# A change to a kernel

A Trainium2 kernel in raw Bass. Each change is traced through the code before it is run; then its result is given, and at the end why.

## The inputs

From the reference program:

~~~python
D_MODEL = 1024
BATCH = 1
SEQ = 512
DEPTH = 1
MEM_LEN = 256
ROPE_THETA = 500000.0
EPS = 1e-6
NEG = -1e30
Q_BLOCK = 128
N_BRANCH = 3
BRANCH_WIDTH = 512
A_HEADS = 8
A_HEAD_DIM = 64
A_ROT = A_HEAD_DIM // 4
IDX_HEADS = 8
IDX_DIM = 64
IDX_ROT = IDX_DIM // 4
TOPK_MAX = 256
B_HEADS = 8
B_NOPE = 64
B_ROPE = 32
B_VDIM = 64
B_QK = B_NOPE + B_ROPE
B_Q_RANK = 384
B_KV_RANK = 256
M_HEADS = 4
M_HEAD_DIM = 128
SPLITS = (
    A_HEADS * A_HEAD_DIM,
    A_HEADS * A_HEAD_DIM,
    A_HEADS * A_HEAD_DIM,
    IDX_HEADS * IDX_DIM,
    IDX_DIM,
    IDX_HEADS,
    BRANCH_WIDTH,
    B_Q_RANK,
    B_KV_RANK,
    B_ROPE,
    BRANCH_WIDTH,
    M_HEADS * M_HEAD_DIM,
    BRANCH_WIDTH,
    N_BRANCH * D_MODEL,
)
D_IN = (4 * A_HEADS * A_HEAD_DIM + IDX_DIM + IDX_HEADS + BRANCH_WIDTH
        + B_Q_RANK + B_KV_RANK + B_ROPE + BRANCH_WIDTH
        + M_HEADS * M_HEAD_DIM + BRANCH_WIDTH + N_BRANCH * D_MODEL)
POOL_WINDOWS = (2, 4, 8, 16)
N_HEADS = 16
def setup_inputs(seed=0):
    out = dict(first_inputs(seed))
    for name, value in second_inputs(seed + 1).items():
        if name != "x":
            out[name + "_2"] = value
    return out
def setup_inputs(seed=0):
    import zlib
    import numpy as np
    out = dict(_drawn_inputs(seed))
    spreads = {}
    factors = {'g_norm': 8.0,
     'g_qn_a': 8.0,
     'g_kn_a': 8.0,
     'g_cq': 8.0,
     'g_ckv': 8.0,
     'g_qn_b': 8.0,
     'g_kn_b': 8.0,
     'g_mem': 8.0,
     'g_qn_m': 8.0,
     'g_kn_m': 8.0,
     'pe_k_2': 64.0,
     'pe_v_2': 30.28,
     'norm_mix_2': 8.0,
     'w_in_2': 5.917,
     'w_pool_2': 6.052,
     'pool_scale_2': 8.0,
     'w_ck1_2': 8.0,
     'w_ck2_2': 8.0,
     'w_cv1_2': 8.0,
     'w_cv2_2': 8.0,
     'w_proj_pool_2': 6.054,
     'w_proj_nsa_2': 8.0,
     'w_out_2': 5.795,
     'norm_mlp_2': 64.0,
     'w_ff1_2': 8.0,
     'w_ff2_2': 8.0}
    for name, (base, spread) in spreads.items():
        noise = np.random.default_rng([zlib.crc32(name.encode()), seed]).standard_normal(out[name].shape)
        drawn = base * np.exp(spread * noise) if base else spread * noise
        out[name] = __import__('jax').numpy.asarray(drawn.astype(out[name].dtype))
    for name, factor in factors.items():
        out[name] = (out[name] * factor).astype(out[name].dtype)
    return out
~~~

## The kernel

This version passes the check below. Parts that the changes do not touch are left out, as marked.

~~~python
from contextlib import ExitStack
import itertools
import numpy as np
import concourse.bass as bass
from concourse import mybir
ALU = mybir.AluOpType
ACT = mybir.ActivationFunctionType
AX = mybir.AxisListType
F32 = mybir.dt.float32
F32R = mybir.dt.float32r
I32 = mybir.dt.int32
P = 128
S = 512
TT = S // P
D = 1024
KT = D // P
# ... lines 17 to 27 left out
GATED, MERGED, XRES = 512, 1536, 3816
# ... lines 29 to 54 left out
IN1_FEATURES = (5, 7, 9)
IN1_TWICE = 1
# ... lines 57 to 63 stand in the diff
ITEMS = (1, 6, 7, 5, 4, 2, 3)
ITEMS_D, ITEMS_P = (6, 1, 7, 5, 4), (2, 3)
# ... lines 66 to 120 left out
def strips_emptied(who, through):
    return sum(who == g for g in STRIPS[:through + 1])
def at(i, count):
    if isinstance(i, int):
        return count(i)
    step = count(2) - count(1)
    return i * step + (count(1) - step)
def wait(eng, sem, value):
    if not isinstance(value, int) or value > 0:
        eng.wait_ge(sem, value)
# ... lines 131 to 164 left out
def two_block_kernel(
# ... lines 166 to 169 left out
    with ExitStack() as ctx:
# ... lines 171 to 174 left out
        def place(name, shape, dt=F32, where=None):
            n = int(np.prod(shape[1:]))
            if where is None:
                where = top[0]
                top[0] += -(-n // 8) * 8
                assert top[0] <= SIZE, (name, top[0])
            return nc.alloc_sbuf_tensor_at(name, shape, dt, offset=base + 4 * where)
        proj = place("proj", [P, TT, GATES])
        projr = place("projr", [P, TT, GATES], F32R, where=0)
        xt_hi = place("xt_hi", [P, KT, S], F32R)
        xt_lo = place("xt_lo", [P, KT, S], F32R)
# ... lines 186 to 189 left out
        E = top[0]
# ... lines 191 to 229 left out
        item_hi, item_lo = {}, {}
# ... lines 231 to 242 left out
        part_sums = [place(f"part_sum{k}", [P, 2, S], where=E - 4096 + 1024 * k) for k in range(3)]
# ... lines 244 to 277 left out
        for name, src, w in (("qb", g_qn_b[0:1, 64:96], 0), ("kb", g_kn_b[0:1, 64:96], 32),
                             ("qa", g_qn_a[0:1, 0:16], 64), ("ka", g_kn_a[0:1, 0:16], 80)):
# ... lines 280 to 286 stand in the diff
        wc2 = place("wc2", [P, 2, 2, 64], where=A + 320)
        hid_t = place("hid_t", [P, 2, P], where=A + 576)
# ... lines 289 to 294 left out
        r_cols = place("r_cols", [P, TT, P], where=top[0])
        r_rows = place("r_rows", [P, S], where=top[0])
        ang = place("ang", [P, 4, TT, 24])
        cos1 = place("cos1", [P, TT, 24])
        sin1 = place("sin1", [P, TT, 24])
# ... lines 300 to 305 stand in the diff
        half = place("half", [P, 8])
        m8 = place("m8", [P, 8])
# ... lines 308 to 319 left out
        queries2 = [queries, [projr[:, h // 2, XRES + S * (h % 2):XRES + S * (h % 2) + S] for h in range(HEADS)]]
        keys2 = [[[k_parts[:, kind, part, :] for part in range(2)] for kind in range(2)],
                 [[projr[:, 2 * kind + part, U2:U2 + S] for part in range(2)] for kind in range(2)]]
        index_keys = [ix_k[:, part, :] for part in range(2)]
        ys_a = (beside[:, :, 32:544], beside[:, :, 544:1056])
        x1_d = nc.dram_tensor("x1_d", (S, D), F32, kind="Internal").ap()
        bank = [ctx.enter_context(nc.psum_tensor(f"bank{i}", [P, 512], F32)) for i in range(8)]
        VEC = dict(norm=0, mem=8, qb=16, kb=17, qa=18, ka=19, qm=20, km=21,
                   mix=22, mlp=30, pool=38, cq=42, ckv=45, pek=47, pev=63)
        names = (
            "x_in", "x_in1", "x_in2", "x_rest", "norm_in", "gains_in", "ident_in", "mem_in", "cst_in", "late_in", "vec_in", "pos_in", "row_in", "xres_in", "spilled", "w1_in", "wc2_in", "w1v_in",
# ... lines 331 to 343 stand in the diff
        landed_lo = [ctx.enter_context(nc.semaphore(f"landed_lo{i}")) for i in range(RING)]
        landed = [ctx.enter_context(nc.semaphore(f"landed{i}")) for i in range(RING)]
        UNITS, PASSES = [], []
        STAGE_UNITS, STAGE_PASSES = {}, {}
        def add_pass(stage, units, **empty):
            STAGE_UNITS.setdefault(stage, [len(UNITS), 0])
            STAGE_PASSES.setdefault(stage, [len(PASSES), 0])
            for j, u in enumerate(units):
                UNITS.append(dict(dict(start=True, stop=True, gate=None, k_lo=None), **u,
# ... lines 353 to 390 left out
        def nsa_unit(g, pair, i, kind, odd):
            h = 2 * pair + odd
            u = dict(q=queries2[g][h][:, i * P:(i + 1) * P], scale=64 ** -0.5, stop=kind == 2,
# ... lines 394 to 400 stand in the diff
        for g in range(2):
            for pair in range(HEADS // 2):
                add_pass("n", [nsa_unit(g, pair, i, kind, odd)
                               for kind in (1, 2) for i in LARGE_SMALL for odd in range(2)],
# ... lines 405 to 519 left out
            sp.wait_ge(sem["half_set"], 1)
# ... lines 521 to 584 left out
                        sp.wait_ge(sem["emptied_d"], strips_emptied("D", STRIP_OUT1 - 3))
# ... lines 586 to 601 left out
                        sp.wait_ge(sem["x_added"], 8)
# ... lines 603 to 624 left out
                        sp.wait_ge(sem["product_done"], f * 7 + (PRODUCTS.index(RAW_FREE[name]) - 6))
# ... lines 626 to 629 left out
            sp.wait_ge(sem["xt_hi"], 24)
            sp.wait_ge(sem["xt_lo"], 24)
# ... lines 632 to 649 left out
            pool.memset(vec_b[0:6, :], 1.0).then_inc(sem["half_set"], 1)
            pool.wait_ge(sem["half_set"], 1)
            pool.memset(half[:], -0.5).then_inc(sem["half_set"], 1)
            pool.wait_ge(sem["half_set"], 2)
            pows = [0]
            def inv_sqrt(n):
                pool.wait_ge(sem["stat_ready"], pows[0] + 1)
                pool.tensor_tensor(rstd[:, 0:n], stat[:, 0:n], half[:, 0:n], ALU.pow).then_inc(sem["pow_done"], 1)
# ... lines 658 to 700 left out
                pool.wait_ge(sem["stat_ready"], pows[0] + 1)
                pool.tensor_tensor(rstd_x[:, c:c + n], stat[:, first:first + n], half[:, 0:n], ALU.pow)\
                    .then_inc(sem["pow_done"], 1)
# ... lines 704 to 716 left out
                pool.wait_ge(sem["emptied_a"], strips_emptied("A", IN1_AT[IN1_FEATURES[n]]))
# ... lines 718 to 769 left out
                pool.wait_ge(sem["item_lo"], at(i, lambda j: 5 * t(j) + 5))
                for m in ITEMS_P:
                    pool.wait_ge(sem["item_hi"], at(i, lambda j: 7 * t(j) + ITEMS.index(m) + 1))
                    pool.tensor_tensor(item_lo[m][:], quarter[item_of[m]][:], item_hi[m][:].bitcast(F32), ALU.subtract)\
                        .then_inc(sem["item_lo_p"], 1)
# ... lines 775 to 784 left out
                pool.wait_ge(sem["stat_of"], t + 1)
                pool.tensor_tensor(rstd[:, t:t + 1], stat[:, t:t + 1], half[:, 0:1], ALU.pow).then_inc(sem["pow_of"], 1)
        @block.tensor
        def _(pe):
# ... lines 789 to 803 left out
            def transposes(pieces):
                def work(b):
                    o = 0
                    for src, k, m in pieces:
                        ins = pe.transpose(b[0:m, o:o + k], src, ident[0:k, 0:k])
                        o += k
                    return ins
                return work
# ... lines 812 to 824 left out
                    pe.wait_ge(sem["emptied_a" if who == "A" else "emptied_d"],
                               at(i, lambda j: strips_emptied(who, strip(j) - 2)))
# ... lines 827 to 885 left out
                    pe.wait_ge(sem["x_added"], 8 * (r - 1) + 4 * (k // 4) + 4)
                transposes([(proj[:, t, XRES + P * k:XRES + P * k + P], P, P) for t in range(TT)])(bank[k if r else k % 4])\
                    .then_inc(sem["x_turned"], 1)
# ... lines 889 to 928 left out
            def raw_parts(r):
                def before(kt):
# ... lines 931 to 934 left out
                    pe.wait_ge(sem["xt_hi"], ready)
                    pe.wait_ge(sem["xt_lo"], ready)
                    if r == 0 and kt in (2, 3):
# ... lines 938 to 946 stand in the diff
                o = bank[b][:, c:c + w["k"].shape[-1]]
                ins = pe.matmul(o, w["q"], w["k"], start=True, stop=w["k_lo"] is None)
                if w["k_lo"] is not None:
                    ins = pe.matmul(o, w["q"], w["k_lo"], start=False, stop=True)
# ... lines 951 to 973 left out
            def strip_left(n):
                pe.wait_ge(sem["emptied_a"], strips_emptied("A", n))
            def strip_scaled(n):
                pe.wait_ge(sem["emptied_d"], strips_emptied("D", n))
# ... lines 978 to 996 left out
                    pe.wait_ge(sem["r1_spread"], 1)
# ... lines 998 to 1049 left out
                    pe.wait_ge(sem["xt_hi"], k + 1)
                    term(xt_hi, w_hi, k, k == 0)
                    pe.wait_ge(sem["xt_lo"], k + 1)
# ... lines 1053 to 1178 left out
                        pe.wait_ge(sem["gate_half"], half_no)
# ... lines 1180 to 1182 left out
                    pe.wait_ge(sem["gate_half"], half_no)
# ... lines 1184 to 1206 left out
                    pe.wait_ge(sem["gate_half"], half_no + 1)
# ... lines 1208 to 1275 left out
                    pe.wait_ge(sem["emptied_a"], strips_emptied("A", STRIP_IN2 + 1))
# ... lines 1277 to 1281 left out
                    pe.wait_ge(sem["emptied_a"], strips_emptied("A", STRIP_IN2 + 2))
                    pe.wait_ge(sem["r_spread"], 1)
                    group("rb", 0, transposes([(r_cols[:, t, :], P, P) for t in range(TT)]))
            def hidden(b):
                for lp in range(16):
                    c = W1C + 256 * (lp % 4)
                    pe.matmul(b[0:64, 0:256], flat[0][:, lp, :], proj[:, lp // 4, c:c + 256], start=lp == 0, stop=lp == 15,
                              skip_group_check=True)
                    ins = pe.matmul(b[64:P, 0:256], flat[1][:, lp, :], w1v[:, lp, :], start=lp == 0, stop=lp == 15,
                                    skip_group_check=True)
                return ins
            def hidden_layers(kt):
                if kt == 3:
                    pe.wait_ge(sem["emptied_a"], strips_emptied("A", STRIP_IN2 + 3))
# ... lines 1296 to 1310 left out
                    pe.wait_ge(sem["emptied_a"], strips_emptied("A", STRIP_IN2 + 4))
# ... lines 1312 to 1347 left out
                    pe.wait_ge(sem["emptied_a"], strips_emptied("A", STRIP_IN2 + 5))
# ... lines 1349 to 1356 left out
                    pe.wait_ge(sem["emptied_d"], strips_emptied("D", STRIP_M2))
# ... lines 1358 to 1420 left out
            def last_strip(s, p0):
# ... lines 1422 to 1424 left out
                h_hi, h_lo = h_last
                for t in range(TT):
# ... lines 1427 to 1433 left out
                    ins.then_inc(sem["tile_done"], 1)
            def product(m, banks, first):
# ... lines 1436 to 1443 left out
                ins.then_inc(sem["product_done"], 1)
            def seven_products(i, parity, t):
                def taken(n):
                    pe.wait_ge(sem["product_added"], at(i, lambda j: 7 * t(j) + n))
                pe.wait_ge(sem["h_hi"], at(i, lambda j: 3 * t(j) + 3))
                pe.wait_ge(sem["h_lo"], at(i, lambda j: 3 * t(j) + 3))
                two, one, three = 4 * parity, 4 * parity + 2, 4 - 4 * parity
                for m in PRODUCTS:
                    n = ITEMS.index(m)
                    pe.wait_ge(sem["item_hi"], at(i, lambda j: 7 * t(j) + n + 1))
                    if m in ITEMS_P:
                        pe.wait_ge(sem["item_lo_p"], at(i, lambda j: 2 * t(j) + ITEMS_P.index(m) + 1))
                    else:
                        pe.wait_ge(sem["item_lo"], at(i, lambda j: 5 * t(j) + ITEMS_D.index(m) + 1))
# ... lines 1458 to 1463 left out
                    elif m == 7:
# ... lines 1465 to 1471 stand in the diff
                        product(4, two, False)
# ... lines 1473 to 1478 left out
            def ff_step(i, parity, t):
                if not isinstance(i, int):
                    pe.wait_ge(sem["product_added"], at(i, lambda j: 7 * t(j) - 1))
                ff_up(i, lambda j: STRIP_FF + 1 + t(j), lambda j: PAIR_FF + 4 + 4 * t(j))
# ... lines 1483 to 1489 stand in the diff
                ff_step(i, 0, lambda j: 2 * j)
            def last_rows(kt):
                if kt % 2 == 0:
                    pe.wait_ge(sem["h_hi"], 22 + kt // 2)
                    pe.wait_ge(sem["h_lo"], 22 + kt // 2)
            pe.wait_ge(sem["product_added"], 48)
            strip(0, lambda j: STRIP_LAST, lambda j: PAIR_LAST, 2, h_last, S, False, before=last_rows)
            pe.wait_ge(sem["product_added"], 49)
            last_strip(STRIP_LAST + 1, PAIR_LAST + 2)
        @block.scalar
        def _(act):
# ... lines 1501 to 1516 left out
            def strip_wait(i, s):
                act.wait_ge(sem["pair_used"], at(i, lambda j: strip_end(s(j))))
                sx = s(i if isinstance(i, int) else 1)
                return bank[strip_banks(sx)]
            def turned_hi(r, k, v, pair=None):
                act.wait_ge(sem["x_turned"], 8 * r + k + 1)
                if r:
                    act.wait_ge(sem["pair_used"], pair + 10)
                act.mul(xt_hi[:, k, :], bank[k if r else k % 4][:], vec[:, v + k:v + k + 1]).then_inc(sem["xt_hi"], 1)
            def row_squares(t, src, c, before):
                wait(act, sem["squares"], before)
                act.activation(junk[:, D:2 * D], src, ACT.Square, accum_out=stat[:, c:c + 1]).then_inc(sem["squares"], 1)
            def empty_in1(j):
                banks = strip_wait(0, lambda _: IN1_AT[j])
# ... lines 1531 to 1533 left out
                ins.then_inc(sem["emptied_a"], 1)
            def empty_mem(b):
                banks = strip_wait(0, lambda _: MEM_AT[b])
                for t in range(2):
                    ins = act.mul(kvm[:, t, S * b:S * b + S], banks[t][:], rstd_x[:, 4 + t:5 + t])
                ins.then_inc(sem["emptied_a"], 1)
            def gate1_tanh(s, g):
                act.wait_ge(sem["emptied_d"], strips_emptied("D", s))
                act.activation(g, g, ACT.Tanh, scale=0.5).then_inc(sem["gate1_tanh"], 1)
# ... lines 1543 to 1550 left out
                act.activation(parts[2 * k][0:64], b[0:64, :], ACT.Copy).then_inc(sem["first_half_hi"], 1)
# ... lines 1552 to 1570 left out
            def gate_tanh(n, c):
# ... lines 1572 to 1580 left out
                ins.then_inc(sem["sq_made"], 1)
            def rank_squares():
                act.wait_ge(sem["emptied_a"], strips_emptied("A", IN1_AT[6]))
# ... lines 1584 to 1586 left out
                                       accum_out=stat2[:, 8 + 4 * n + t:9 + 4 * n + t]).then_inc(sem["cq_squares"], 1)
            def roots(k, src, n):
                act.wait_ge(sem["mean_made"], k + 1)
                act.activation(rstd[:, 0:n], src[:, 0:n], ACT.Sqrt).then_inc(sem["root_made"], 1)
# ... lines 1591 to 1613 left out
            act.wait_ge(sem["sin_in"], 1)
            act.activation(sin1[:], ang[:, 1], ACT.Sin).then_inc(sem["sin_out"], 1)
            act.activation(cos1[:], ang[:, 1], ACT.Sin, scale=0.5).then_inc(sem["sin_out"], 1)
            in1_hi(6)
            act.wait_ge(sem["pow_done"], 1)
# ... lines 1619 to 1631 left out
            act.wait_ge(sem["pow_done"], 2)
# ... lines 1633 to 1666 left out
            act.wait_ge(sem["emptied_a"], strips_emptied("A", MEM_AT[0]))
            act.wait_ge(sem["ix_acc"], 24)
            act.activation(sq_km[:], kvm[:, :, 0:S], ACT.Square).then_inc(sem["sq_made"], 1)
# ... lines 1670 to 1673 left out
            act.wait_ge(sem["emptied_a"], strips_emptied("A", IN1_AT[4]))
# ... lines 1675 to 1692 left out
            act.wait_ge(sem["cq_squares"], 8)
            empty_in1(8)
            act.wait_ge(sem["emptied_a"], strips_emptied("A", IN1_AT[8]))
            act.activation(sq_m[:], proj[:, :, QM:QM + S], ACT.Square).then_inc(sem["sq_made"], 1)
# ... lines 1697 to 1793 left out
                ins.then_inc(sem["emptied_a"], 1)
                act.wait_ge(sem["emptied_a"], strips_emptied("A", STRIP_UQ + 2 * b))
                act.activation(sq_q[:], proj[:, :, QB + 384 * b:QB + 384 * b + 384], ACT.Square).then_inc(sem["b_squares"], 1)
# ... lines 1797 to 1800 left out
                ins.then_inc(sem["emptied_a"], 1)
                act.wait_ge(sem["emptied_a"], strips_emptied("A", STRIP_UKV + 2 * b))
                act.activation(sq_k[:].rearrange("p t (h d) -> p t h d", h=4),
                               proj[:, :, KVB + S * b:KVB + S * b + S].rearrange("p t (h d) -> p t h d", h=4)[:, :, :, 0:64],
                               ACT.Square).then_inc(sem["b_squares"], 1)
# ... lines 1806 to 1838 left out
                    act.wait_ge(sem["emptied_d"], strips_emptied("D", STRIP_MERGE + 3))
# ... lines 1840 to 1896 left out
            def squares(n, b, scratch):
                act.wait_ge(sem["squares"], 3 + 8 * n + 4 * b)
                for k, t in enumerate(OUT_TILES if n < 2 else range(TT)):
                    act.wait_ge(sem["x_added"], 8 * n + 4 * b + k + 1)
                    act.activation(scratch(t), proj[:, t, XRES + S * b:XRES + S * b + S], ACT.Square,
                                   accum_out=stat[:, 4 * b + t:4 * b + t + 1]).then_inc(sem["squares"], 1)
# ... lines 1903 to 2032 left out
            for half_ in range(2):
                ins = act.activation(yn_hi[:, 4 * half_:4 * half_ + 4, :], yn[:, :, S * half_:S * half_ + S], ACT.Copy)
# ... lines 2035 to 2045 left out
            act.wait_ge(sem["pair_used"], strip_end(STRIP_OUT2 - 3))
# ... lines 2047 to 2065 stand in the diff
                    if name in ("b11", "b21", "b22"):
                        act.wait_ge(sem[{"b11": "quarter_in0", "b21": "quarter_in2", "b22": "quarter_in3"}[name]],
                                    at(i, lambda j: 16 * t(j) + 16))
                    else:
                        act.wait_ge(sem["t_made"], at(i, lambda j: 4 * t(j) + ("t1", "b12", "t2", "t4").index(name) + 1))
                    act.activation(item_hi[m][:], quarter[name][:], ACT.Copy).then_inc(sem["item_hi"], 1)
# ... lines 2072 to 2085 stand in the diff
            squares(2, 0, relu_tile)
            def second_half(t):
                act.wait_ge(sem["y_gained"], t + 1)
                act.wait_ge(sem["pow_of"], t + 1)
                act.mul(proj[:, t, S:2 * S], proj[:, t, S:2 * S], rstd[:, t:t + 1]).then_inc(sem["x_out_a"], 1)
                if t < 2:
                    act.wait_ge(sem["first_gained"], (2, 3)[t])
                    act.mul(proj[:, t, 0:S], proj[:, t, 0:S], rstd[:, t:t + 1]).then_inc(sem["x_out_f"], 1)
                act.wait_ge(sem["x_out_a"], t + 1)
                act.dma_start(out[0, t * P:(t + 1) * P, S:2 * S], proj[:, t, S:2 * S]).then_inc(sem["stored"], 16)
            act.wait_ge(sem["squares"], 3 + 16 + 4)
            for t in range(TT):
                for k in range(2):
                    act.wait_ge(sem["x_added"], 20 + 2 * t + k + 1)
                    c = XRES + S + 256 * k
                    act.activation(proj[:, t, D + 256 * k:D + 256 * k + 256], proj[:, t, c:c + 256], ACT.Square,
                                   accum_out=stat[:, 4 + 4 * k + t:5 + 4 * k + t]).then_inc(sem["squares"], 1)
# ... lines 2103 to 2106 left out
        def _(dve):
            steps = [0]
            def step(ins):
                steps[0] += 1
                ins.then_inc(sem["dve_step"], 1)
                dve.wait_ge(sem["dve_step"], steps[0])
# ... lines 2113 to 2115 left out
            def strip_wait(i, s):
                dve.wait_ge(sem["pair_used"], at(i, lambda j: strip_end(s(j))))
                sx = s(i if isinstance(i, int) else 1)
                return bank[strip_banks(sx)]
# ... lines 2120 to 2130 left out
            def over_rms(k, src, n):
                dve.wait_ge(sem["root_made"], k + 1)
# ... lines 2133 to 2479 left out
            def weigh(strip, first, gated, merged, tiles=(2, 3, 0, 1), final=False):
# ... lines 2481 to 2484 left out
                else:
                    banks = strip_wait(0, lambda j: strip)
                if strip < STRIP_M2:
                    dve.wait_ge(sem["gate1_tanh"], 2 * ((strip - STRIP_MERGE) // 4) + b + 1)
                else:
                    k, b_ = divmod(strip - STRIP_M2 - 2, 4)
                    dve.wait_ge(sem["gate_tanh"], 2 * k + b_ + 1)
# ... lines 2492 to 2495 left out
                if tiles[-1] != 1:
                    ins.then_inc(sem["gate_half"], 1)
                    return
                ins.then_inc(sem["emptied_d"], 1)
                dve.wait_ge(sem["emptied_d"], strips_emptied("D", strip))
# ... lines 2501 to 2508 left out
                dve.sem_inc(sem["gated"], 1)
            def merged_lo(c, n, b):
                for t in (2 * b, 2 * b + 1):
                    dve.wait_ge(sem["mhi"], 4 * n + t + 1)
                    src = mix2[:, 2 * t:2 * t + 2, :] if n else proj[:, t, c:c + D].rearrange("p (a n) -> p a n", a=2)
                    dve.scalar_tensor_tensor(
                        xt_lo[:, 2 * t:2 * t + 2, :], src, 0.5,
                        xt_hi[:, 2 * t:2 * t + 2, :].bitcast(F32), ALU.mult, ALU.subtract).then_inc(sem["mlo"], 1)
            def add_strip(i, s, half_of):
                banks = strip_wait(i, s)
                for t in range(TT):
                    v = proj[:, t, XRES + S * half_of:XRES + S * half_of + S]
                    ins = dve.tensor_tensor(v, v, banks[t][:], ALU.add)
                ins.then_inc(sem["emptied_d"], 1)
            def residual(n, s, b):
# ... lines 2524 to 2530 stand in the diff
                four = lambda m0, tok: (mix2[:, m0:m0 + 4, tok:tok + 256].rearrange("p (a b) n -> p a b n", a=2) if n else
# ... lines 2532 to 2535 left out
                if part == 0:
# ... lines 2537 to 2541 left out
                dve.tensor_tensor(s1, a21, a22, ALU.add).then_inc(sem["row_sums"], 1)
# ... lines 2543 to 2552 left out
            def add_out(n, s, m):
                i = OUT_PRODUCTS.index(m)
                dve.wait_ge(sem["pair_used"], strip_end(s - 1) + 2 * i + 2)
                wait(dve, sem["out_added"], 7 * n + i)
# ... lines 2557 to 2561 left out
                if m in (6, 2, 5, 3):
                    dve.wait_ge(sem["out_added"], 7 * n + i + 1)
                    dve.sem_inc(sem["x_added"], 2)
                if m in (2, 3):
                    dve.sem_inc(sem["emptied_d"], 1)
            def add_and_turn(n, s, v):
# ... lines 2568 to 2575 left out
                dve.wait_ge(sem["squares"], 3 + 8 * n + 8)
                step(dve.tensor_tensor(stat[:, 0:4], stat[:, 0:4], stat[:, 4:8], ALU.add))
                dve.tensor_scalar(stat[:, 0:4], stat[:, 0:4], 1.0 / D, EPS, ALU.mult, ALU.add)\
                   .then_inc(sem["stat_ready"], 1)
                powers[0] += 1
# ... lines 2581 to 2587 stand in the diff
                dve.wait_ge(sem[f"chunk_in{CHUNK_BUFFER[c]}"], 32 * chunk_uses(c))
                dve.tensor_tensor(b11, b12, b11, ALU.subtract).then_inc(sem["chunk_summed"], 1)
# ... lines 2590 to 2622 left out
            def in2_emptied(j):
                dve.wait_ge(sem["emptied_a"], strips_emptied("A", STRIP_IN2 + j))
# ... lines 2625 to 2684 left out
            dve.sem_inc(sem["q_ready"], 1)
            def scale_gates(n, b):
                banks = strip_wait(0, lambda j: STRIP_M2 + 4 * n + b)
# ... lines 2688 to 2690 left out
                ins.then_inc(sem["emptied_d"], 1)
# ... lines 2692 to 2723 left out
                sum_rows(1, b)
            dve.wait_ge(sem["xres_in"], 32)
# ... lines 2726 to 2744 stand in the diff
                dve.wait_ge(sem["h_hi"], at(i, lambda j: 3 * t(j) + 2))
                dve.tensor_tensor(a22_lo[:], a22, a22_hi[:].bitcast(F32), ALU.subtract).then_inc(sem["h_lo"], 1)
                dve.wait_ge(sem["h_hi"], at(i, lambda j: 3 * t(j) + 3))
                dve.tensor_tensor(s_lo[:], h_sums[:], s_hi[:].bitcast(F32), ALU.subtract).then_inc(sem["h_lo"], 1)
            def add_product(i, t, m, banks):
                dve.wait_ge(sem["product_done"], at(i, lambda j: 7 * t(j) + PRODUCTS.index(m) + 1))
                for u in range(2):
                    o = {2: proj[:, u, XRES:XRES + S], 3: proj[:, u, XRES + S:XRES + D],
# ... lines 2753 to 2759 stand in the diff
                        ins = dve.tensor_tensor(part_sums[z][:, u, :], part_sums[z][:, u, :], bank[banks + u][:], ALU.add)
                ins.then_inc(sem["product_added"], 1)
            def weight_sums(i, t):
                t1, t2, t4 = quarter["t1"][:], quarter["t2"][:], quarter["t4"][:]
                b11, b12, b21, b22 = (quarter[n][:] for n in ("b11", "b12", "b21", "b22"))
                dve.wait_ge(sem["quarter_in0"], at(i, lambda j: 16 * t(j) + 16))
                dve.wait_ge(sem["quarter_in1"], at(i, lambda j: 16 * t(j) + 16))
                dve.tensor_tensor(t1, b12, b11, ALU.subtract).then_inc(sem["t_made"], 1)
                dve.wait_ge(sem["quarter_in3"], at(i, lambda j: 16 * t(j) + 16))
                dve.wait_ge(sem["t_made"], at(i, lambda j: 4 * t(j) + 1))
                dve.tensor_tensor(b12, b22, b12, ALU.subtract).then_inc(sem["t_made"], 1)
                dve.tensor_tensor(t2, b22, t1, ALU.subtract).then_inc(sem["t_made"], 1)
                dve.wait_ge(sem["quarter_in2"], at(i, lambda j: 16 * t(j) + 16))
# ... lines 2773 to 2779 stand in the diff
                dve.tensor_tensor(h_sums[:, 3], a12, h_sums[:, 1], ALU.subtract).then_inc(sem["h_summed"], 1)
            def weights_lo(i, t):
                for m in ITEMS_D:
                    dve.wait_ge(sem["item_hi"], at(i, lambda j: 7 * t(j) + ITEMS.index(m) + 1))
                    dve.tensor_tensor(item_lo[m][:], quarter[item_of[m]][:], item_hi[m][:].bitcast(F32), ALU.subtract)\
                       .then_inc(sem["item_lo"], 1)
            def ff_step(i, parity, t):
                two, one, three = 4 * parity, 4 * parity + 2, 4 - 4 * parity
                if not isinstance(i, int):
                    add_product(i, lambda j: t(j) - 1, 3, 4 * parity)
                row_sums(i, t)
                if not isinstance(i, int):
# ... lines 2792 to 2798 stand in the diff
                add_product(i, t, 7, two)
                add_product(i, t, 5, three)
                add_product(i, t, 4, two)
                add_product(i, t, 2, one)
            def step_(i, t, n, ins):
# ... lines 2804 to 2813 stand in the diff
                ff_step(i, 1, lambda j: 2 * j - 1)
                ff_step(i, 0, lambda j: 2 * j)
            for k, half_ in enumerate((slice(0, 2), slice(2, 4))):
                dve.wait_ge(sem["h_hi"], 22 + k)
                dve.tensor_tensor(h_last[1][:, half_], h_raw[:, half_], h_last[0][:, half_].bitcast(F32), ALU.subtract)\
                   .then_inc(sem["h_lo"], 1)
            add_product(7, lambda j: 6, 3, 4)
# ... lines 2821 to 2834 stand in the diff
                dve.tensor_tensor(proj[:, t, 0:S], proj[:, t, XRES:XRES + S], gfin[:, 0:S], ALU.mult)\
                   .then_inc(sem["first_gained"], 1)
            def first_half(t, gained):
                dve.wait_ge(sem["first_gained"], gained)
                dve.wait_ge(sem["pow_of"], t + 1)
                dve.tensor_scalar(proj[:, t, 0:S], proj[:, t, 0:S], rstd[:, t:t + 1], None, ALU.mult)\
                   .then_inc(sem["x_out"], 1)
            for t in range(TT):
# ... lines 2843 to 2849 stand in the diff
                dve.wait_ge(sem["x_added"], 20 + 2 * t + 2)
                dve.tensor_tensor(proj[:, t, S:2 * S], proj[:, t, XRES + S:XRES + 2 * S], gfin[:, S:2 * S], ALU.mult)\
# ... lines 2852 to 2854 left out
                dve.wait_ge(sem["squares"], 23 + 2 * t + 1)
                step(dve.tensor_scalar(stat[:, t:t + 1], stat[:, t:t + 1], stat[:, 4 + t:5 + t], D * EPS, ALU.add, ALU.add))
                dve.wait_ge(sem["squares"], 23 + 2 * t + 2)
                dve.tensor_tensor(stat[:, t:t + 1], stat[:, t:t + 1], stat[:, 8 + t:9 + t], ALU.add)\
                   .then_inc(sem["stat_of"], 1)
# ... lines 2860 to 2881 left out
~~~

## The check

Each version is built for the chip and then run in the instruction-level simulator with its race detector on. The run must end, and the outputs must be finite and agree with the reference within bounds. A version can fail by a data race, a semaphore race, a deadlock, NaN or inf, wrong values, a read of memory that it has not written, or a refusal by the build. The simulator fills memory that was never written with NaN and refuses most reads of bytes that still belong to an earlier tile.

## Change 1, to the kernel above

~~~diff
--- before.py
+++ after.py
@@ -57,7 +57,7 @@
 STRIP_GATE0, STRIP_UQ, STRIP_UKV, STRIP_GATE1, STRIP_MERGE, STRIP_OUT1, STRIP_IN2, STRIP_M2, STRIP_OUT2, STRIP_FF = (
     12, 13, 14, 17, 16, 28, 30, 36, 44, 46)
 STRIPS = ("A" * 12 + "D" + "AAAA" + "D" + "DD" + "DDDD" * 2 + "DD" + "A" * 6 + "D" * 8 + "DD"
-          + "D" * 8 + "DD")
+          + "A" * 8 + "DD")
 PAIRS_OF = [4] * 13 + [2, 1, 2, 1] + [4] + [2, 2] + [4, 4, 2, 2] * 2 + [10, 4] + [4] * 6 + [4, 4, 2, 2, 4, 4, 4, 4] + [10, 4] + [4] * 8 + [2, 2]
 PAIR_LAST, STRIP_LAST = PAIR_FF + 32, STRIP_FF + 8
 PRODUCTS = (6, 1, 7, 5, 4, 2, 3)
@@ -280,7 +280,6 @@
             rows[name] = (place("row_" + name, [P, src.shape[1]], where=top[0] - 512 + w), src)
         A = top[0]
         allow = place("allow", [P, 1280 - P])
-        r_squared = place("r_squared", [P, S], where=A)
         kcv = place("kcv", [32, 2, 2, 64], where=A)
         cmp_rows = place("cmp_rows", [P, 2, S], where=A)
         kc_t = place("kc_t", [P, 2, 32], where=A + 1088)
@@ -300,6 +299,7 @@
         stat = place("stat", [P, 64])
         stat2 = place("stat2", [P, 32])
         newton = place("newton", [P, 64])
+        r_squared = newton[:, 0:TT]
         kr_sq = place("kr_sq", [P, TT])
         rstd = place("rstd", [P, 64])
         rstd_x = place("rstd_x", [P, 8])
@@ -331,13 +331,13 @@
             "pool_in", "wpool_in", "fin_in", "stored",
             "hi_made", "lo_made", "pair_used", "emptied_a", "emptied_d",
             "group_done", "group_a", "group_d",
-            "squares", "sq_made", "cq_squares", "b_squares", "mean_made", "root_made", "gate_half", "x_added", "x_turned", "xt_hi", "xt_lo", "r1_spread", "first_half_hi", "gate1_tanh", "r_spread", "r_turned", "r_kept", "gate_tanh", "tile_done", "stat_of", "pow_of", "stat_ready", "pow_done", "dve_step", "sin_in", "sin_out", "half_set",
+            "squares", "sq_made", "cq_squares", "b_squares", "mean_made", "root_made", "gate_half", "x_added", "x_turned", "xt_hi", "xt_lo", "r1_spread", "first_half_hi", "gate1_tanh", "r_spread", "gate_tanh", "tile_done", "stat_of", "pow_of", "stat_ready", "pow_done", "dve_step", "sin_in", "sin_out", "half_set",
             "ready_for_t", "qk_ready", "cq_ready", "b_ready", "kc_ready", "q_ready", "ix_scores", "ix_relu", "ix_acc", "z_scaled", "z_ready", "z_tanh",
             "scores", "masked", "exps", "rsums", "normed", "probs_t", "copied_a", "copied_d", "applied", "o_emptied",
             "strip_half", "heads_turned", "heads_a", "heads_d", "cmp_scores", "cmp_evicted", "cmp_turned", "cmp_taken", "cmp_shifted", "cmp_exp", "cmp_rsum", "cmp_normed", "cmp_t", "cmp_copied_a", "cmp_copied_d",
             "y_moved", "yn_hi", "yn_lo", "ysa_hi", "ysa_lo", "ys_hi", "ys_lo", "gated", "merged_in", "mhi", "mlo",
             "tanh_in", "tanh_out", "flats", "hid_in", "h_hi", "h_lo", "h_summed", "half_sums",
-            "quarter_in0", "quarter_in1", "quarter_in2", "quarter_in3", "t_made", "item_hi", "item_lo", "item_lo_p", "u_made", "r_squared", "product_done", "product_added", "sums_joined",
+            "quarter_in0", "quarter_in1", "quarter_in2", "quarter_in3", "t_made", "item_hi", "item_lo", "item_lo_p", "relu", "h_made", "product_done", "product_added", "sums_joined",
             "zeros_set", "keys_twice", "chunk_in0", "chunk_in1", "chunk_summed", "chunk_hi", "chunk_lo", "chunk_out0", "chunk_out1", "row_sums", "sums_hi", "sums_lo", "out_added",
             "first_hi", "first_lo", "y_gained", "x_out", "x_out_f", "x_out_a", "first_gained")
         sem = {n: ctx.enter_context(nc.semaphore(n)) for n in names}
@@ -394,7 +394,7 @@
                      start=pair % 2 == 0 and i == LARGE_SMALL[0] and kind == 1,
                      gate=gsig[:, i, 24 * g + 3 * h + kind:24 * g + 3 * h + kind + 1])
             vc = (VS2, VW2)[kind - 1] + 64 * g
-            k_hi, k_lo = (part[:, 0:max(i + 1, 2) * P] for part in keys2[g][kind - 1])
+            k_hi, k_lo = (part[:, 0:(i + 1) * P] for part in keys2[g][kind - 1])
             u.update(k=k_hi, k_lo=k_lo, n=(i + 1) * P, mask=causal_mask(i),
                      v=[proj[:, t, vc:vc + 64] for t in range(i + 1)])
             return unit(h, i, **u)
@@ -938,9 +938,6 @@
                         pe.wait_ge(sem["xt_lo"], 2 * kt - 2)
                         turn_x(0, 2 * kt)
                         turn_x(0, 2 * kt + 1)
-                    if r == 2 and kt == 7:
-                        pe.wait_ge(sem["r_spread"], 2)
-                        transposes([(r_cols[:, t, :], P, P) for t in range(TT)])(bank[4]).then_inc(sem["r_turned"], 1)
                 return before
             def scores(u, b, c=0):
                 w = UNITS[u]
@@ -1465,7 +1462,7 @@
                         taken(1)
                         product(7, two, False)
                     elif m == 5:
-                        pe.wait_ge(sem["emptied_d"], at(i, lambda j: strips_emptied("D", STRIP_FF + 1 + t(j))))
+                        pe.wait_ge(sem["emptied_a"], at(i, lambda j: strips_emptied("A", STRIP_FF + 1 + t(j))))
                         product(5, three, True)
                     elif m == 4:
                         taken(3)
@@ -1483,7 +1480,6 @@
                 seven_products(i, parity, t)
             ff_up(0, lambda j: STRIP_FF, lambda j: PAIR_FF,
                   before=raw_parts(2))
-            pe.wait_ge(sem["r_kept"], 1)
             ff_step(0, 0, lambda j: 0)
             with pe.Fori(1, 4) as i:
                 ff_step(i, 1, lambda j: 2 * j - 1)
@@ -2047,19 +2043,27 @@
             merged_hi(1, lambda t: mix2[:, 2 * t:2 * t + 2, :])
             raw_hi(1, VEC["mlp"], PAIR_OUT2, PAIR_FF, S, relu_tile)
             next_hi(PAIR_FF + 5, S)
-            act.wait_ge(sem["r_turned"], 1)
-            act.activation(r_rows[:], bank[4][:], ACT.Copy).then_inc(sem["r_kept"], 1)
             for q in range(6, 8):
                 next_hi(PAIR_FF + q, S)
             h_raw = proj[:, :, 3200:3712]
             def rows_hi(i, t):
-                act.wait_ge(sem["emptied_d"], at(i, lambda j: strips_emptied("D", STRIP_FF + t(j))))
+                act.wait_ge(sem["h_made"], at(i, lambda j: t(j) + 1))
                 if not isinstance(i, int):
                     act.wait_ge(sem["product_done"], at(i, lambda j: 7 * t(j)))
                 act.activation(a1_hi[:], h_raw[:, :, 0:256], ACT.Copy).then_inc(sem["h_hi"], 1)
                 act.activation(a22_hi[:], h_raw[:, 2:4, 256:512], ACT.Copy).then_inc(sem["h_hi"], 1)
                 act.wait_ge(sem["h_summed"], at(i, lambda j: t(j) + 1))
                 act.activation(s_hi[:], h_sums[:], ACT.Copy).then_inc(sem["h_hi"], 1)
+            def hidden(i, f):
+                banks = strip_wait(i, lambda j: STRIP_FF + f(j))
+                wait(act, sem["h_lo"], at(i, lambda j: 3 * f(j)))
+                wait(act, sem["h_summed"], at(i, f))
+                for m in range(4):
+                    ins = act.activation(h_raw[:, m, :], banks[m][:], ACT.Relu)
+                    if m == 3:
+                        ins.then_inc(sem["emptied_a"], 1)
+                act.wait_ge(sem["emptied_a"], at(i, lambda j: strips_emptied("A", STRIP_FF + f(j))))
+                act.sem_inc(sem["relu"], 1)
             def items_hi(i, t):
                 for m in ITEMS:
                     name = item_of[m]
@@ -2072,14 +2076,17 @@
             def ff_step(i, t):
                 if isinstance(i, int):
                     items_hi(i, t)
+                hidden(i, t)
                 rows_hi(i, t)
                 if not isinstance(i, int):
                     items_hi(i, t)
                 his(i, lambda j: PAIR_FF + 8 + 4 * t(j))
             ff_step(0, lambda j: 0)
-            with act.Fori(1, 7) as i:
-                ff_step(i, lambda j: j)
-            act.wait_ge(sem["emptied_d"], strips_emptied("D", STRIP_FF + 7))
+            with act.Fori(1, 4) as i:
+                ff_step(i, lambda j: 2 * j - 1)
+                ff_step(i, lambda j: 2 * j)
+            hidden(7, lambda j: j)
+            act.wait_ge(sem["h_made"], 8)
             act.wait_ge(sem["pair_used"], PAIR_LAST)
             for half_ in (slice(0, 2), slice(2, 4)):
                 act.activation(h_last[0][:, half_], h_raw[:, half_], ACT.Copy).then_inc(sem["h_hi"], 1)
@@ -2524,7 +2531,8 @@
                 banks = strip_wait(0, lambda j: s + b)
                 for t in range(TT):
                     v = proj[:, t, XRES + S * b:XRES + S * b + S]
-                    dve.tensor_tensor(v, v, banks[t][:], ALU.add).then_inc(sem["x_added"], 1)
+                    dve.scalar_tensor_tensor(v, banks[t][:], r_squared[:, t:t + 1], v, ALU.mult, ALU.add)\
+                       .then_inc(sem["x_added"], 1)
                 dve.wait_ge(sem["x_added"], 8 * n + 4 * b + 4)
                 dve.sem_inc(sem["emptied_d"], 1)
             def sum_rows(n, part):
@@ -2581,7 +2589,10 @@
                 for k in range(4, 8):
                     turned_lo(n + 1, k, v)
                 dve.wait_ge(sem["pow_done"], powers[0])
-                dve.tensor_copy(r_cols[:], rstd[:, 0:4].unsqueeze(2).to_broadcast([P, TT, P])).then_inc(sem["r_spread"], 1)
+                if n == 0:
+                    dve.tensor_copy(r_cols[:], rstd[:, 0:4].unsqueeze(2).to_broadcast([P, TT, P])).then_inc(sem["r_spread"], 1)
+                else:
+                    step(dve.tensor_tensor(r_squared, rstd[:, 0:4], rstd[:, 0:4], ALU.mult))
             def sum_chunk(c):
                 raw_ = chunk[CHUNK_BUFFER[c]][0]
                 b11, b12, b21, b22 = (raw_[:, k, :] for k in range(4))
@@ -2726,19 +2737,9 @@
             add_and_turn(1, STRIP_OUT2, VEC["mlp"])
             h_raw = proj[:, :, 3200:3712]
             a11, a12, a21, a22 = h_raw[:, 0:2, 0:256], h_raw[:, 2:4, 0:256], h_raw[:, 0:2, 256:512], h_raw[:, 2:4, 256:512]
-            def hidden(i, f):
-                banks = strip_wait(i, lambda j: STRIP_FF + f(j))
-                wait(dve, sem["h_hi"], at(i, lambda j: 3 * f(j)))
-                wait(dve, sem["h_lo"], at(i, lambda j: 3 * f(j)))
-                for m in range(4):
-                    ins = dve.scalar_tensor_tensor(h_raw[:, m, :], banks[m][:], 0.0, r_squared[:], ALU.max, ALU.mult)
-                ins.then_inc(sem["u_made"], 1)
             def square(i, f):
-                banks = strip_wait(i, lambda j: STRIP_FF + f(j))
-                dve.wait_ge(sem["u_made"], at(i, lambda j: f(j) + 1))
-                for m in range(4):
-                    ins = dve.scalar_tensor_tensor(h_raw[:, m, :], banks[m][:], 0.0, h_raw[:, m, :], ALU.max, ALU.mult)
-                ins.then_inc(sem["emptied_d"], 1)
+                dve.wait_ge(sem["relu"], at(i, lambda j: f(j) + 1))
+                dve.tensor_tensor(h_raw, h_raw, h_raw, ALU.mult).then_inc(sem["h_made"], 1)
             def rows_lo(i, t):
                 dve.wait_ge(sem["h_hi"], at(i, lambda j: 3 * t(j) + 1))
                 dve.tensor_tensor(a1_lo[:], h_raw[:, :, 0:256], a1_hi[:].bitcast(F32), ALU.subtract).then_inc(sem["h_lo"], 1)
@@ -2753,7 +2754,8 @@
                          4: proj[:, 2 + u, XRES:XRES + S], 5: proj[:, 2 + u, XRES + S:XRES + D]}.get(m)
                     z = {1: 0, 6: 1, 7: 2}.get(m)
                     if o is not None:
-                        ins = dve.tensor_tensor(o, o, bank[banks + u][:], ALU.add)
+                        r = 2 * (m in (4, 5)) + u
+                        ins = dve.scalar_tensor_tensor(o, bank[banks + u][:], r_squared[:, r:r + 1], o, ALU.mult, ALU.add)
                     elif isinstance(i, int):
                         ins = dve.tensor_copy(part_sums[z][:, u, :], bank[banks + u][:])
                     else:
@@ -2773,7 +2775,7 @@
                 dve.wait_ge(sem["t_made"], at(i, lambda j: 4 * t(j) + 3))
                 dve.tensor_tensor(t4, b21, t2, ALU.subtract).then_inc(sem["t_made"], 1)
             def row_sums(i, t):
-                dve.wait_ge(sem["emptied_d"], at(i, lambda j: strips_emptied("D", STRIP_FF + t(j))))
+                dve.wait_ge(sem["h_made"], at(i, lambda j: t(j) + 1))
                 dve.tensor_tensor(h_sums[:, 2], a11, a21, ALU.subtract)
                 step_(i, t, 0, dve.tensor_tensor(h_sums[:, 0], a21, a22, ALU.add))
                 step_(i, t, 1, dve.tensor_tensor(h_sums[:, 1], h_sums[:, 0], a11, ALU.subtract))
@@ -2792,7 +2794,6 @@
                     weight_sums(i, t)
                 rows_lo(i, t)
                 weights_lo(i, t)
-                hidden(i, lambda j: t(j) + 1)
                 add_product(i, t, 6, two)
                 square(i, lambda j: t(j) + 1)
                 add_product(i, t, 1, one)
@@ -2804,10 +2805,6 @@
                 ins.then_inc(sem["half_sums"], 1)
                 dve.wait_ge(sem["half_sums"], at(i, lambda j: 2 * t(j) + n + 1))
             weight_sums(0, lambda j: 0)
-            dve.wait_ge(sem["r_kept"], 1)
-            dve.tensor_tensor(r_squared[:], r_rows[:], r_rows[:], ALU.mult).then_inc(sem["r_squared"], 1)
-            dve.wait_ge(sem["r_squared"], 1)
-            hidden(0, lambda j: 0)
             square(0, lambda j: 0)
             ff_step(0, 0, lambda j: 0)
             with dve.Fori(1, 4) as i:
@@ -2821,14 +2818,18 @@
             dve.wait_ge(sem["fin_in"], 16)
             step(dve.tensor_scalar(gfin[:], gfin[:], D ** 0.5, None, ALU.mult))
             dve.wait_ge(sem["product_added"], 49)
-            upper, lower = proj[:, 0:2, XRES:XRES + D], proj[:, 2:4, XRES:XRES + D]
-            for v, z in ((upper[:, :, S:D], 0), (lower[:, :, 0:S], 0), (lower[:, :, S:D], 0)):
-                ins = dve.tensor_tensor(v, v, part_sums[z][:], ALU.add)
-            ins.then_inc(sem["sums_joined"], 1)
+            def join(z, row, c):
+                for u in range(2):
+                    t = 2 * row + u
+                    v = proj[:, t, XRES + S * c:XRES + S * c + S]
+                    ins = dve.scalar_tensor_tensor(v, part_sums[z][:, u, :], r_squared[:, t:t + 1], v, ALU.mult, ALU.add)
+                return ins
+            join(0, 0, 1)
+            join(0, 1, 0)
+            join(0, 1, 1).then_inc(sem["sums_joined"], 1)
             dve.wait_ge(sem["sums_joined"], 1)
-            for v, z in ((upper[:, :, S:D], 1), (lower[:, :, S:D], 2)):
-                ins = dve.tensor_tensor(v, v, part_sums[z][:], ALU.add)
-            ins.then_inc(sem["sums_joined"], 1)
+            join(1, 0, 1)
+            join(2, 1, 1).then_inc(sem["sums_joined"], 1)
             dve.wait_ge(sem["sums_joined"], 2)
             residual(2, STRIP_LAST, 0)
             def gain_first(t):
@@ -2843,7 +2844,8 @@
                 dve.wait_ge(sem["tile_done"], t + 1)
                 for k in range(2):
                     v = proj[:, t, XRES + S + 256 * k:XRES + S + 256 * k + 256]
-                    dve.tensor_tensor(v, v, bank[4 * ((STRIP_LAST + 1) % 2) + t][:, 256 * k:256 * k + 256], ALU.add)\
+                    dve.scalar_tensor_tensor(v, bank[4 * ((STRIP_LAST + 1) % 2) + t][:, 256 * k:256 * k + 256],
+                                             r_squared[:, t:t + 1], v, ALU.mult, ALU.add)\
                        .then_inc(sem["x_added"], 1)
                 if 0 < t < TT - 1:
                     gain_first(2 * (t - 1))
~~~

### Trace

1. The diff in order.
 - `STRIPS`: strips 46 to 53 go from D to A.
 - The `r_squared` placement at `where=A` goes; it becomes `newton[:, 0:TT]`.
 - Semaphores `r_turned`, `r_kept`, `u_made`, `r_squared` go; `relu`, `h_made` come.
 - `nsa_unit` key slices go from `max(i + 1, 2) * P` to `(i + 1) * P`.
 - PE loses the transposes into `bank[4]` and its `r_kept` wait; product 5 waits on `emptied_a`.
 - ACT loses the `r_rows` copy, gains `hidden` (banks to `h_raw`, Relu), and its loop becomes three trips of two steps.
 - DVE: `residual`, `add_product`, the joins and the last tiles multiply by `r_squared`; `hidden` goes; `square` works in SBUF; `add_and_turn(1)` makes `r_squared`.

2. Strip numbering. The string gives 12 A (0-11), D 12, A 13-16, D 17-19, D 20-27, DD 28-29, A 30-35, D 36-43, DD 44-45, then A 46-53, DD 54-55. This agrees with `STRIP_FF` = 46 and `STRIP_LAST` = 54. Within 46-53 the A count rises by one per strip, so `at` is linear there. The loop waits `STRIP_FF + f(j)` use counts at 47 and 49 (odd step) and 48 and 50 (even step): slope 2, correct for i = 1, 2, 3.

3. PE strip reuse: `at(i, lambda j: strips_emptied(who, strip(j) - 2))`. In the loop `strip(1) - 2` is 46 for the odd step and 47 for the even, both A; the peeled step has 45, D. The line that picks `who` is left out. Even if that wait were weak, the loop's own `product_added >= 7t - 1` covers it: those additions come after `square(t)` on DVE, which waits `relu`, which ACT raises after emptying strip t. `strip(STRIP_LAST)` waits `product_added` 48, after `square(7)`.

4. Is the algebra kept? Before, `h = max(u,0)*r²*max(u,0)` scaled each token of `h`. Now `h = relu(u)²` and the r² comes at the output. The seven products mix token halves, so r² must belong to the destination row. `o` for m = 2, 3 is tile `u`, with r = u; for m = 4, 5 it is tile `2 + u`, with r = 2 + u. `part_sums` stay unscaled until `join`, which uses `t = 2 * row + u`. Joins: z0 to (0,1), (1,0), (1,1); then z1 to (0,1) and z2 to (1,1). The removed lines had upper S:D, lower 0:S, lower S:D for 0, then upper S:D for 1 and lower S:D for 2. Identical. `residual` and the last tiles add `bank[t]` with column t, and their `h_last` is unscaled too. All terms carry r² exactly once.

5. Does `residual` also serve n = 0 or 1, where r² would be wrong? `add_out` gives 2 to `x_added` for m in (6, 2, 5, 3), that is 8 per n, exactly the amount `squares` and `turn_x` expect. The one printed call is `residual(2, STRIP_LAST, 0)`, bringing 16 to 20, and the last tiles wait from 20. Closed by the counts.

6. Who writes `r_squared` before use? `step(dve.tensor_tensor(r_squared, rstd[:, 0:4], ...))` after `pow_done`, followed by its own DVE wait. First reader is `add_product` in `ff_step(0)`. Overlap: `r_cols` and `r_rows` take 512 words from the base where `ang` (384), `cos1` (96), `sin1` (96) stand, 576 in all; `stat`, `stat2`, `newton` follow, beyond the overlay. No later `newton` write is printed; some lines are left out. Pool later writes `rstd[:, t:t+1]`, after `stat_of`, after the read. `r_spread` 1 is still raised for n = 0, and its waiter remains; the waiter for 2 is removed along with the increment.

7. `h_raw` hand-over. First trip: `hidden(0)` waits pair_used through strip 46, skips the zero waits, writes four slices, raises `emptied_a`, waits for it, then `relu` = 1. `square(0)` waits 1 and makes `h_made` = 1; `rows_hi(0)` and `row_sums(0)` wait 1. Older users of this proj region: strip 46 on PE required `xt_hi` and `xt_lo` 24, which follow the last squares and turning work. Next trip, f = 1: `h_lo >= 3`, `h_summed >= 1`. `h_lo` 3 follows the `h_hi` waits, so ACT's own copies are complete; `h_summed` 1 ends the reads by `row_sums`. Middle, f = 4: 12 and 4. Last, `hidden(7)`: 21 and 7, with seven row steps done. `h_made` 8 comes from `square(7)`, then `h_hi` 22 and 23 as the last rows wait.

8. Does the move to ACT close a cycle? Trip t = 1: PE raises strip 2 after `product_added >= 6`, then takes `h_hi` 6. Product 5 waits ACT's emptying of strip 2. ACT reaches `hidden(2)` after `rows_hi(1)`, `items_hi(1)`, `his(1)`; it needs `h_lo` 6 and `h_summed` 2. DVE gives both before `add_product(6)`, then `square(2)` waits `relu` 3. No piece of that waits on product 5. `his(1)` prepares strip 3 pairs; by its place it can need at most slots of strips already consumed before the products. The body of `his` is left out, but the call had stride 4 per trip, so a stride of 8 keeps the same slots. The last trip, t = 5 and 6, is alike, and `hidden(7)` follows `his` for pair `PAIR_LAST`.

9. PSUM. Strip t + 1 lies in banks 4 - 4p to 7 - 4p. ACT reads them while DVE adds product 6 or PE writes 6, 1, 7 in 4p to 4p + 3: different banks, as the Trainium skill's PSUM page demands between engines. PE writes 4 - 4p for product 5 only after `emptied_a`. Product 6 of step t writes strip t's own banks after `h_hi` 3t + 3, raised after ACT's reads. Product 3 of t - 1, in the 4p banks, comes after strip t was emptied. Here lies the reason for two steps per trip: `strip_wait` takes `s(1)`, 47 or 48, so the bank set is fixed per step.

10. New operands. `scalar_tensor_tensor` takes one PSUM tensor, one SBUF tensor and a [P,1] fp32 scalar; the Trainium skill's PSUM page allows VectorE one PSUM tensor input, and pointer scalars do not count. `join` has two SBUF inputs from partition 0. Both reads in `square` are the same tensor. ACT Relu from PSUM to SBUF fp32 is ordinary. Within each group the joins touch distinct columns, and a wait on `sums_joined` stands before the second pair.

11. `nsa_unit`, i = 0: key width falls from 256 to 128, equal to `n=(i + 1) * P`. `scores` writes `bank[b][:, c:c + w["k"].shape[-1]]`, so exactly n columns are written. The question is a reader that takes 256 for i = 0; the softmax lines are left out, but `n` and the values `range(i + 1)` call for 128 only. For i = 1 to 3 nothing changes.

12. Range: without r², `h` grows with the residual's square, but fp32 and the hi/lo split are relative, so rounding stays similar unless token norms differ greatly between halves. Nothing finite turns to inf at plausible sizes.

13. Weighing: no certain fault is found. The riskiest new access is ACT's Relu write of `h_raw` in the loop, closed by `wait(act, sem["h_lo"], at(i, lambda j: 3 * f(j)))` with the `h_summed` wait. What remains is unseen use of `newton`, the unseen choice of `who`, and a 256-wide score reader. The forecast is a pass.

Verdict before the run: it passes the check (chance of passing: 86 in 100).

### Result

The version passed the check. It also gave the right result on a Trainium2 chip.

## Why change 1 passed

A near version failed with a data race:

~~~text
PsumBankConflict: PSUM bank conflict (core 0): Activation READ(bank4) and the earlier PE WRITE(bank4) both use PSUM bank 4, partitions 0-31, and nothing orders them: the earlier instruction is PE instruction #5889 and engine Activation is only synchronized with PE instructions through #5880.
Prior Instruction I-9070 :  PE Matmult out=[dt.float32@bank4_set:[[512, 128], [1, 512]]] in=[dt.float32r@item_hi6_113_set+512:[[1024, 128], [1, 512]], dt.float32r@s_lo_117_set+768:[[2048, 128], [1, 128]]] start_tensor_calc=False stop_tensor_calc=True tile_size=(128, 128) tile_position=(0, 0) 
[cut]
~~~

From that version to this one:

~~~diff
--- before.py
+++ after.py
@@ -2083,6 +2083,7 @@
                 his(i, lambda j: PAIR_FF + 8 + 4 * t(j))
             ff_step(0, lambda j: 0)
-            with act.Fori(1, 7) as i:
-                ff_step(i, lambda j: j)
+            with act.Fori(1, 4) as i:
+                ff_step(i, lambda j: 2 * j - 1)
+                ff_step(i, lambda j: 2 * j)
             hidden(7, lambda j: j)
             act.wait_ge(sem["h_made"], 8)
~~~

The change moves the emptying of each hidden strip to ACT. Inside a loop, `strip_wait` fixes its banks once: `sx = s(i if isinstance(i, int) else 1)`. Strips alternate between banks 4 to 7 (47, odd) and 0 to 3 (48, even). A trip must therefore cover two strips, as `with act.Fori(1, 4) as i:` does with `2 * j - 1` and `2 * j`. `s(1)` is then 47 in one call and 48 in the other.

The near version had `act.Fori(1, 7)` with `ff_step(i, lambda j: j)`. The wait on `pair_used` still moved on, but the bank was always strip 47's. In trip 2 ACT waited for strip 48, in banks 0 to 3, and read from bank 4. PE's odd step puts product 6 there (`two` = 4 * parity = 4). The message names that pair: an Activation read of bank4 and PE #5889 writing bank4 from `item_hi6`, with ACT synchronized only through PE #5880. That the read belongs to trip 2 is likely; the message gives no trip.

The deciding rule is in the code: one Python body gives one fixed bank set per call. The Trainium skill's PSUM page supplies the hazard, that two engines must not access one bank and quadrant at once. The near version on a chip: not run.

The trace in hindsight. The forecast was right. Step 9 decided it: it noted that `strip_wait` takes `s(1)`, 47 or 48, and gave that as the reason for two steps per trip. Step 13 ranked the `h_raw` write highest instead, though its `h_lo` and `h_summed` waits do close it.

Recounted: 16 to 20 for `x_added`, 576 words under the overlay, 21 and 7 at `hidden(7)`, 48 after `square(7)`.

Step 8 rested on the left-out body of `his`, step 6 on unseen users of `newton`, step 11 on unseen softmax lines, and step 12 on a guess about range. The pass, in the simulator and on the chip, shows that none of these broke this run.

To carry over. When work on alternating PSUM banks moves into another engine's runtime loop, check how the bank is chosen at build time: the body must cover a full period of the alternation, because a wait value can follow the loop index while the bank stays fixed.
